# A change to a kernel

A Trainium2 kernel in Tile. Each change is traced through the code before it is run; then its result is given, and at the end why.

## The inputs

From the reference program:

~~~python
D_MODEL = 1024
BATCH = 1
SEQ = 512
DEPTH = 2
GRID_W = 64
CTX_LEN = 256
HEAD_DIM = 64
N_HEADS = D_MODEL // HEAD_DIM
HEADS_A = N_HEADS // 2
HEADS_B = N_HEADS - HEADS_A
GQA_GROUP = 4
KV_A = HEADS_A // GQA_GROUP
KV_B = HEADS_B // GQA_GROUP
WINDOW = 128
Q_BLOCK = 128
HEADS_C = D_MODEL // (2 * HEAD_DIM)
FFN_HIDDEN = ((8 * D_MODEL // 3 + 255) // 256) * 256
ROPE_THETA = 10000.0
EPS = 1e-6
NEG_INF = -1e30
N_EVEN = (DEPTH + 1) // 2
N_ODD = DEPTH // 2
EVEN_IN = (HEADS_A + 2 * KV_A + HEADS_B + 2 * KV_B) * HEAD_DIM
EVEN_OUT = (HEADS_A + HEADS_B) * HEAD_DIM
ODD_IN = 3 * 2 * HEADS_C * HEAD_DIM
ODD_OUT = HEADS_C * 2 * HEAD_DIM
kernel_name = "hybrid_dit_window_axial_diff_prefix"
_drawn_inputs = setup_inputs
def setup_inputs(seed: int = 0) -> dict:
    key = jax.random.key(seed)
    ks = jax.random.split(key, 26)
    f32 = jnp.float32
    def nrm(k, shape, s):
        return jax.random.normal(k, shape, f32) * s
    def gain(k, shape):
        return 1.0 + 0.02 * jax.random.normal(k, shape, f32)
    D, F, d = D_MODEL, FFN_HIDDEN, HEAD_DIM
    return {
        "x": nrm(ks[0], (BATCH, SEQ, D), 1.0),
        "c": nrm(ks[1], (BATCH, D), 1.0),
        "ctx": nrm(ks[2], (BATCH, CTX_LEN, D), 1.0),
        "c_ctx": nrm(ks[3], (D,), 1.0),
        "mod_w": nrm(ks[4], (DEPTH, D, 6 * D), 0.5 * D ** -0.5),
        "mod_b": nrm(ks[5], (DEPTH, 6 * D), 0.02),
        "norm_mix_w": gain(ks[6], (DEPTH, D)),
        "norm_ffn_w": gain(ks[7], (DEPTH, D)),
        "ev_w_in": nrm(ks[8], (N_EVEN, D, EVEN_IN), D ** -0.5),
        "ev_w_out": nrm(ks[9], (N_EVEN, EVEN_OUT, D), EVEN_OUT ** -0.5),
        "ev_qn_a": gain(ks[10], (N_EVEN, d)),
        "ev_kn_a": gain(ks[11], (N_EVEN, d)),
        "ev_qn_b": gain(ks[12], (N_EVEN, d)),
        "ev_kn_b": gain(ks[13], (N_EVEN, d)),
        "ev_sink_a": nrm(ks[14], (N_EVEN, HEADS_A), 0.5),
        "od_w_in": nrm(ks[15], (N_ODD, D, ODD_IN), D ** -0.5),
        "od_w_out": nrm(ks[16], (N_ODD, ODD_OUT, D), ODD_OUT ** -0.5),
        "od_qn": gain(ks[17], (N_ODD, d)),
        "od_kn": gain(ks[18], (N_ODD, d)),
        "od_lq1": nrm(ks[19], (N_ODD, d), 0.1),
        "od_lk1": nrm(ks[20], (N_ODD, d), 0.1),
        "od_lq2": nrm(ks[21], (N_ODD, d), 0.1),
        "od_lk2": nrm(ks[22], (N_ODD, d), 0.1),
        "od_subln": gain(ks[23], (N_ODD, 2 * d)),
        "ffn_w_in": nrm(ks[24], (DEPTH, D, 2 * F), D ** -0.5),
        "ffn_w_out": nrm(ks[25], (DEPTH, F, D), F ** -0.5),
    }
def setup_inputs(seed=0):
    import zlib
    import numpy as np
    out = dict(_drawn_inputs(seed))
    spreads = {}
    factors = {'norm_mix_w': 8.0,
     'norm_ffn_w': 6.625,
     'ev_qn_a': 8.0,
     'ev_kn_a': 8.0,
     'ev_qn_b': 8.0,
     'ev_kn_b': 8.0,
     'ev_sink_a': 8.0,
     'od_qn': 8.0,
     'od_kn': 8.0,
     'od_lq1': 8.0,
     'od_lk1': 8.0,
     'od_lq2': 37.516,
     'od_lk2': 8.0,
     'od_subln': 197.35}
    for name, (base, spread) in spreads.items():
        noise = np.random.default_rng([zlib.crc32(name.encode()), seed]).standard_normal(out[name].shape)
        drawn = base * np.exp(spread * noise) if base else spread * noise
        out[name] = __import__('jax').numpy.asarray(drawn.astype(out[name].dtype))
    for name, factor in factors.items():
        out[name] = (out[name] * factor).astype(out[name].dtype)
    return out
~~~

## The kernel

This version passes the check below. Parts that the changes do not touch are left out, as marked.

~~~python
import math
from contextlib import ExitStack
import numpy as np
import concourse.bass as bass
import concourse.tile as tile
from concourse import mybir
from concourse._compat import with_exitstack
F32 = mybir.dt.float32
F32R = mybir.dt.float32r
BF16 = mybir.dt.bfloat16
AF = mybir.ActivationFunctionType
ALU = mybir.AluOpType
AX = mybir.AxisListType
AP = bass.AP
P = 128
D = 1024
KT = D // P
SEQ = 512
CTX = 256
NT = (SEQ + CTX) // P
NTX = SEQ // P
TOK = SEQ + CTX
HD = 64
FFN = 2816
NF = FFN // P
# ... lines 26 to 29 left out
CTX_FIRST = (4, 5, 0, 1, 2, 3)
# ... lines 31 to 40 left out
    return AP(ap.tensor, ap.offset + step, dims[:-1] + [[2 * step, n // 2], [-step, 2]])
def bc(ap, pos, n):
    dims = [list(d) for d in ap.ap]
    return AP(ap.tensor, ap.offset, dims[:pos] + [[0, n]] + dims[pos:])
def dram_rows(ap, n=P):
    return AP(ap.tensor, ap.offset, [[0, n]] + [list(d) for d in ap.ap])
@with_exitstack
def backbone(es: ExitStack, tc: tile.TileContext, x, c, ctx, c_ctx, mod_w, mod_b, norm_mix_w, norm_ffn_w,
             ev_w_in, ev_w_out, ev_qn_a, ev_kn_a, ev_qn_b, ev_kn_b, ev_sink_a,
             od_w_in, od_w_out, od_qn, od_kn, od_lq1, od_lk1, od_lq2, od_lk2, od_subln,
             ffn_w_in, ffn_w_out, consts, masks, rope, out):
    nc = tc.nc
    PSUM = bass.MemoryType.PSUM
# ... lines 54 to 62 stand in the diff
        marks[ins.ins.engine] = ins.ins
        return ins
    def behind_marks():
        stack = ExitStack()
        for ins in marks.values():
            stack.enter_context(tc.issue_after(ins))
        return stack
    def phase_pool(name, side="left"):
        return tc.tile_pool(name=name, bufs=1, side=side, reuse_waits="tile")
    class Pool:
        def __init__(self, name, side="left"):
            self.cm = phase_pool(name, side)
            self.pool = self.cm.__enter__()
        def close(self):
            self.cm.__exit__(None, None, None)
    def raw_tile(shape, name):
        return keep.tile(shape, F32, name=name, tag="raw", bufs=2)
    def acc_tile(name, n=512, one=None):
        if one is None:
            one = turn["acc"] = 1 - turn["acc"]
        return p_1.tile([P, 512], F32, name=name, tag=f"acc{one}")[:, :n]
    def tr_tile(name, shape, dt=F32, one=None):
        if one is None:
            one = turn["tr"] = 1 - turn["tr"]
        return p_1.tile(shape, dt, name=name, tag=f"tr{one}")
    def f32(ap):
        return ap.bitcast(F32)
# ... lines 90 to 92 left out
    rows = start.pool.tile([48, P], F32, name="rows")
    nc.scalar.dma_start(rows[0:8, :], c.rearrange("o (k p) -> (o k) p", p=P))
    nc.scalar.dma_start(rows[8:16, :], c_ctx.rearrange("(k p) -> k p", p=P))
    nc.scalar.dma_start(rows[16:32, :], norm_mix_w.rearrange("l (k p) -> (l k) p", p=P))
    nc.scalar.dma_start(rows[32:48, :], norm_ffn_w.rearrange("l (k p) -> (l k) p", p=P))
# ... lines 98 to 101 left out
    nc.scalar.copy(identr, ident)
    identb = cp.tile([P, P], BF16, name="identb")
    nc.scalar.copy(identb, ident)
# ... lines 105 to 107 left out
    nc.scalar.copy(maskb, mk)
    neghalf = cp.tile([P, 8], F32, name="neghalf")
    nc.gpsimd.memset(neghalf, -0.5)
    nc.scalar.activation(rows[0:16, :], rows[0:16, :], AF.Silu)
    pcol = tr_tile("pcol", [P, 48])
    nc.tensor.transpose(pcol, rows, ident[0:48, 0:48])
    cols = cp.tile([P, 48], F32, name="cols")
    nc.vector.tensor_copy(cols, pcol)
    pb = tr_tile("pb", [P, 96])
    nc.tensor.transpose(pb, brows, ident[0:96, 0:96])
    bcol = cp.tile([P, 2, 6, KT], F32, name="bcol")
    nc.vector.tensor_copy(bcol.rearrange("p l j k -> p (l j k)"), pb)
    s_pad = cp.tile([P, KT, 32], F32, name="s_pad")
    nc.gpsimd.memset(s_pad, 0.0)
    nc.vector.tensor_copy(s_pad[:, :, 0:2], cols[:, 0:16].rearrange("p (i k) -> p k i", i=2))
# ... lines 123 to 128 left out
    modc = [cp.tile([P, 6, KT, 2], F32, name=f"modc{l}") for l in range(2)]
    aff = [cp.tile([P, 2, KT, 2], F32, name=f"aff{l}") for l in range(2)]
    def mod_chunk(l, part, n, new_tile, pool, bank, wide=None, room=("modr", 1)):
        width, pieces = 256, 2
        c0 = part * D + n * width
        ps = p_1.tile([P, width], F32, name="mod", tag=bank) if wide is None else \
            wide.tile([P, 1024], F32, name="mod", tag="sc")[:, :width]
        kp = KT // pieces
        ws = []
        for pc in range(pieces):
# ... lines 139 to 141 left out
            ws.append(w)
        for i, k in enumerate([*range(kp, KT), *range(kp)]):
            j = i % 4
            nc.tensor.matmul(ps[32 * j:32 * j + 32, :], s_pad[:, k, :], ws[k // kp][:, k % kp, :],
                             start=i < 4, stop=i >= 4, tile_position=(0, 32 * j))
        r = pool.tile([P, width], F32, name="modr", tag=room[0], bufs=room[1])
        nc.scalar.copy(r, ps)
# ... lines 149 to 156 left out
    def mod_chunks_by_pool(chunks, pool):
        width = 256
        all_accs = []
        for l, part, n, streams in chunks:
            c0 = part * D + n * width
            accs = [pool.tile([P, width], F32, name="ma", tag="ma", bufs=4) for _ in range(streams)]
            for pc in range(2):
# ... lines 164 to 166 left out
                for i, acc in reversed(list(enumerate(accs))):
                    pr = pool.tile([P, 4, width], F32, name="modp", tag="mp", bufs=1) if i else w
                    for k in range(4):
                        kk = 8 * i + 4 * pc + k
                        nc.scalar.activation(pr[:, k], w[:, k], AF.Copy, scale=cols[:, kk:kk + 1])
# ... lines 172 to 177 left out
            all_accs.extend(accs)
        ps = tr_tile("modrow", [P, width])
        for j, acc in enumerate(all_accs):
# ... lines 181 to 184 left out
        nc.scalar.copy(r[:32 * m], ps[:32 * m])
        ps = tr_tile("modcol", [P, 2, m])
# ... lines 187 to 193 left out
    def add_mod(l, part, k0, k1, ps, streams):
        mc = modc[l][:, part, k0:k1, 0:streams]
        nc.vector.tensor_tensor(mc, ps, bc(bcol[:, l, part, k0:k1], 2, streams), ALU.add)
        if part in (1, 4):
            f = 0 if part == 1 else 1
            w0 = 16 + 16 * f + 8 * l
            nc.vector.scalar_tensor_tensor(aff[l][:, f, k0:k1, 0:streams], mc, 1.0,
                                           bc(cols[:, w0 + k0:w0 + k1], 2, streams), ALU.add, ALU.mult)
    def gate_row(l, part, i, pool, bank=None):
        ps = tr_tile("gps", [KT, P])
        nc.tensor.transpose(ps, modc[l][:, part, :, i], ident)
        row = small.tile([KT, P], F32, name="grow", tag="grow", bufs=2)
        nc.vector.tensor_copy(row, ps)
        mem = dram.tile([KT, P], F32, name="gmem", tag="gmem", bufs=2)
        nc.sync.dma_start(mem, row)
        g = pool.tile([P, D], F32, name=f"g{i}", tag=f"g{i}")
        nc.sync.dma_start(g, dram_rows(mem.rearrange("k p -> (k p)")))
        return g
# ... lines 212 to 222 left out
    def norm_steps(t, xt, l, f, pool, tags=(("nh", 2), ("nhc", 2)), room=None):
# ... lines 224 to 232 left out
        hi, lo = tile_T(0, t), tile_T(1, t)
# ... lines 234 to 248 left out
        for _ in norm_steps(*args, **kw):
# ... lines 250 to 256 left out
    def unit(pool, views, shape, bufs, name, sub=None, new_tile=raw_tile):
        raw = new_tile(shape, name + "r")
        for dst, src in views(raw):
            nc.sync.dma_start(dst, src)
        if callable(pool):
            hi, lo = pool(shape)
        else:
            p_hi, p_lo = pool if isinstance(pool, tuple) else (pool, pool)
            hi = p_hi.tile(shape, F32R, name=name + "h", tag="whi", bufs=bufs)
            lo = p_lo.tile(shape, F32R, name=name + "l", tag="wlo", bufs=bufs)
# ... lines 267 to 356 left out
    def residual(xt, ps, g, n, pool=None, eng=nc.vector, rb=2):
# ... lines 358 to 360 left out
    def split(pool, src, shape, tag, bufs):
        hi = pool.tile(shape, F32R, name=tag + "h", tag=tag + "h", bufs=bufs)
        lo = pool.tile(shape, F32R, name=tag + "l", tag=tag + "l", bufs=bufs)
# ... lines 364 to 366 left out
    def weights0(b, wp, sub, new_tile=raw_tile):
        qc, kc, vc = ((b * 256, 512 + 64 * b, 640 + 64 * b) if b < 2 else
                      (768 + (b - 2) * 256, 1280 + 64 * (b - 2), 1408 + 64 * (b - 2)))
        ws = []
# ... lines 371 to 417 left out
    def attend0(b, t, state, o_t, sink, negsink, mp):
# ... lines 419 to 438 left out
        for hp in range(2):
# ... lines 440 to 442 left out
            for hh in range(2):
                sc = p_sc.tile([P, 1024], F32, name="sc", tag="sc")
# ... lines 445 to 463 left out
                es_ = small.tile([P, 2], F32, name="es", tag="es")
# ... lines 465 to 511 left out
    def in_proj1(h, tabs, wp, st, wh, qp):
        wc, tb = tabs
        ws = []
# ... lines 515 to 566 left out
    def attend1(h, t, state, o_t, nlam, subln, mp):
# ... lines 568 to 571 left out
        for a in range(2):
            sc = p_sc.tile([P, 1024], F32, name="sc", tag="sc")
# ... lines 574 to 614 left out
    class OutProj:
        def __init__(self, l, units, o_t, xs):
            self.l, self.units, self.ws, self.o_t, self.xs, self.g = l, units, [], o_t, xs, {}
# ... lines 618 to 620 left out
        def weights(self, n=KT, behind=True):
            with behind_marks() if behind else ExitStack():
                self.ws.extend(w for _, w in zip(range(n), self.units))
        def operand(self, t, k0=0, k1=KT):
            ohi, olo = tile_T(0, t), tile_T(1, t)
            if self.l == 0:
                self.xs[t] = load_x(t)
                nc.scalar.copy(ohi, self.o_t[t])
                nc.gpsimd.tensor_sub(olo, self.o_t[t], f32(ohi))
                return
            while k0 < k1:
# ... lines 632 to 636 left out
                nc.scalar.copy(ohi[:, ks], pt)
                nc.vector.tensor_sub(olo[:, ks], pt, f32(ohi[:, ks]))
                k0 += m
            if k1 == KT:
                self.xs[t] = load_x(t, True)
        def some(self, ps, t, n, ks, first, last):
            ohi, olo = tile_T(0, t), tile_T(1, t)
            for k in ks:
                a, b = (z[:, n * 512:(n + 1) * 512] for z in self.ws[k])
                nc.tensor.matmul(ps, ohi[:, k, :], a, start=k == first, stop=False)
                nc.tensor.matmul(ps, ohi[:, k, :], b, start=False, stop=False)
                self.at = nc.tensor.matmul(ps, olo[:, k, :], a, start=False, stop=k == last)
        def begin(self, t, n, bank, ks=range(KT)):
            ps = acc_tile("ops", one=bank)
            self.some(ps, t, n, ks, ks[0], None)
            return ps
        def end(self, ps, t, n, ks, pool=None, add=nc.vector):
            self.some(ps, t, n, ks, None, ks[-1])
            residual(self.xs[t], ps, self.g[0 if t < NTX else 1], n, pool, add, 1)
        def sum(self, t, n, bank=None, pool=None, add=nc.vector, ks=range(KT)):
            ps = acc_tile("ops", one=bank)
            self.some(ps, t, n, ks, ks[0], ks[-1])
            residual(self.xs[t], ps, self.g[0 if t < NTX else 1], n, pool, add, 1)
        def sums(self, t, bank=None, pool=None, add=nc.vector, order=(range(KT), range(KT))):
            for n in range(2):
                self.sum(t, n, bank, pool, add, order[n])
        def last_sums(self, t):
            ohi, olo = tile_T(0, t), tile_T(1, t)
            ps = p_sc.tile([P, 1024], F32, name="ops", tag="sc")
            for k in range(KT):
                for x, j, q in ((ohi, 0, 0), (ohi, 1, 1), (olo, 0, 2)):
                    for n in range(2):
                        c = slice(n * 512, (n + 1) * 512)
                        nc.tensor.matmul(ps[:, c], x[:, k, :], self.ws[k][j][:, c],
                                         start=k == 0 and q == 0, stop=k == KT - 1 and q == 2)
            for n in range(2):
                residual(self.xs[t], ps[:, n * 512:(n + 1) * 512], self.g[0 if t < NTX else 1], n)
    def ffn(l, xs, ntok, wp, fp, done, mods=()):
        n_tok = ntok * P
        segs = [(0, SEQ)] + ([(SEQ, TOK)] if ntok > NTX else [])
        first_segs = segs if ntok > NTX else [(0, SEQ // 2), (SEQ // 2, SEQ)]
        g = None
        wo, hid = [], []
        for p in range(NF // 2):
            def w_in(c0, name):
                res = []
                for u in range(2):
                    def views(raw, u=u):
                        yield raw, ffn_w_in[l, u * 512:(u + 1) * 512, c0:c0 + 256].rearrange(
                            "(j p) n -> p j n", p=P)
                    res.append(unit(wp[0].pool, views, [P, 4, 256], 4, name))
                return res
            wg, wu = w_in(p * 256, "wg"), w_in(FFN + p * 256, "wu")
            for j in range(2):
                def views(raw, j=j):
                    yield raw, ffn_w_out[l, (2 * p + j) * P:(2 * p + j + 1) * P, :]
                wo.append(unit(wp[1].pool, views, [P, D], 4, "wd"))
            def half(j, w, ps, sgs):
                for sg in sgs:
                    for k in range(KT):
                        whi, wlo = (z[:, k % 4, j * P:(j + 1) * P] for z in w[k // 4])
                        for a, b, q in ((whi, 0, 0), (whi, 1, 1), (wlo, 0, 2)):
                            for s0, s1 in sg:
                                nc.tensor.matmul(ps[:, s0:s1], a, cols_T(b, s0, s1)[:, k, :],
                                                 start=k == 0 and q == 0, stop=k == KT - 1 and q == 2)
            def places():
                if ntok > NTX:
                    return [p_sc.tile([P, 1024], F32, name=name, tag="sc")[:, :n_tok] for name in ("pg", "pu")]
                both = p_sc.tile([P, 1024], F32, name="pgu", tag="sc")
                return both[:, :SEQ], both[:, SEQ:]
            ps = []
            if p == 0 and ntok == NTX:
                ps = [places() for j in range(2)]
                for s in first_segs:
                    for j in range(2):
                        for w, z in zip((wg, wu), ps[j]):
                            half(j, w, z, [[s]])
            for j in range(2):
                if not (p == 0 and ntok == NTX):
                    ps.append(places())
                    if p == 0 and j == 0:
                        for s in first_segs:
                            for w, z in zip((wg, wu), ps[j]):
                                half(j, w, z, [[s]])
                    else:
                        for w, z in zip((wg, wu), ps[j]):
                            half(j, w, z, [segs])
                pg, pu = ps[j]
                sg = fp.tile([P, n_tok], F32, name="sg", tag="sg", bufs=1)
                nc.scalar.activation(sg, pg, AF.Silu)
                nc.vector.tensor_mul(pu, sg, pu)
                hid.append(split(fp, pu, [P, n_tok], "hd", 4))
            for i, mod in enumerate(mods[0] if p == 0 and mods else ()):
                mod_chunk(*mod, lambda shape, name: fp.tile(shape, F32, name=name, tag="mw", bufs=2), fp, f"tr{i % 2}", room=("ma", 4))
            if p and mods and mods[p]:
                mod_chunks_by_pool(mods[p], fp)
            if g is None:
                g = [gate_row(l, 5, i, fp) for i in range(2 if ntok > NTX else 1)]
            if p == NF // 2 - 2:
# ... lines 736 to 738 left out
            for t in CTX_FIRST[:ntok] if ntok > NTX else range(ntok):
                for n in range(2):
                    if whole and t == CTX_FIRST[0]:
                        ps = tr_tile("dps", [P, 512])
                    elif whole:
# ... lines 744 to 750 left out
                        nc.tensor.matmul(ps, hh, a, start=j == 0, stop=False)
                        nc.tensor.matmul(ps, hh, b, start=False, stop=False)
                        nc.tensor.matmul(ps, hl, a, start=False, stop=j == nj - 1)
                    residual(xs[t], ps, g[0 if t < NTX else 1], n)
                    if p == NF // 2 - 1:
                        done(t, n)
            wo, hid = [], []
    class Pinned:
        def __init__(self, eng):
            self.eng = eng
        def __getattr__(self, name):
            op = getattr(self.eng, name)
# ... lines 763 to 769 stand in the diff
        pe, dve, act, pool = (Pinned(e) for e in (nc.tensor, nc.vector, nc.scalar, nc.gpsimd))
        sub, add = ALU.subtract, ALU.add
        first_hid = [fp.tile([P, SEQ], F32R, name=f"hd{z}", tag=f"hd{z}", bufs=4) for z in "hl"]
        def load(f):
            raws = []
            for up in range(2):
                raw = fp.tile([P, KT, P], F32, name="wr", tag="wr", bufs=4)
                c0 = up * FFN + f * P
                nc.sync.dma_start(raw, wf[:, c0:c0 + P].rearrange("(j p) n -> p j n", p=P))
                raws.append((raw[:, :half], raw[:, half:]))
            return raws
        def block():
            return [new_blocks(z) for z in "hl"]
        def halves(raw, a=nc.scalar, v=nc.vector):
            hi, lo = block()
            a.copy(hi, raw)
            v.tensor_sub(lo, raw, f32(hi))
            return hi, lo
        def product(out, a, b, start=True, stop=True, eng=pe):
            for k in range(half):
                for x, y, q in ((a[0], b[0], 0), (a[0], b[1], 1), (a[1], b[0], 2)):
                    eng.matmul(out, x[:, k, :], y[:, k, :], start=start and k == 0 and q == 0,
                               stop=stop and k == half - 1 and q == 2)
        b11, b12, b21, b22 = ([hT[z][0][:, k * half:(k + 1) * half, c * cols:(c + 1) * cols] for z in range(2)]
# ... lines 794 to 806 stand in the diff
            yield
            v.tensor_sub(lo, pu, f32(hi))
            hid.append((hi, lo))
        def first_pair():
            ws, ps = [], []
            for f in range(2):
                ws.append([[halves(r) for r in raw] for raw in load(f)])
                ps.append(places())
            for c, bs in enumerate(((b11, b21), (b12, b22))):
# ... lines 816 to 822 stand in the diff
            nc.sync.dma_start(raw, ffn_w_out[l, f * P:(f + 1) * P, :])
            yield
            hi, lo = new_down("h"), new_down("l")
            act.copy(hi, raw)
            wd.append((hi, lo))
            for c in range(2):
                yield
                s = slice(c * 512, (c + 1) * 512)
                dve.tensor_sub(lo[:, s], raw[:, s], f32(hi[:, s]))
        def group(t, n, keep):
            turn["sum"] = (turn["sum"] + 1) % 4
            ps = p_1.tile([P, 512], F32, name="dps", tag=("acc0", "tr0", "acc1", "tr1")[turn["sum"]])
            for j in range(2):
                down_part(ps, hid[j], wd[j], t, n, j == 0, j == 1)
            acc = xs[t][:, n * 512:(n + 1) * 512]
            if keep:
                act.copy(acc, ps)
            yield
            if not keep:
                dve.tensor_add(acc, acc, ps)
# ... lines 843 to 848 left out
        def end(gen):
            for _ in gen:
                pass
        class Context:
            def terms(self):
                self.t1, self.t2, self.t3 = (room() for room in rooms)
                f1, f2 = (raw_tile([P, half, cols], f"tf{i}") for i in range(2))
                f3, f4 = (fp.tile([P, half, cols], F32, name=f"tf{i}", tag="wr", bufs=4) for i in (2, 3))
                for eng, t, terms in ((pool, f3, ((b22[0], b12[0], sub), (None, b22[1], add), (None, b12[1], sub))),
                                      (dve, f1, ((b12[0], b11[0], sub), (None, b12[1], add), (None, b11[1], sub))),
                                      (dve, f2, ((b22[0], f1, sub), (None, b22[1], add))),
                                      (dve, f4, ((b21[0], f2, sub), (None, b21[1], add)))):
                    for a, b, op in terms:
                        eng.tensor_tensor(t, t if a is None else f32(a), f32(b), op)
                self.raws = (f2, f1, f3)
                self.f4 = f4
            def split(self):
                for t, raw in zip((self.t2, self.t1, self.t3), self.raws):
                    act.copy(t[0], raw)
                    dve.tensor_sub(t[1], raw, f32(t[0]))
            def split_last(self):
                self.t4 = b12
# ... lines 871 to 883 stand in the diff
            def sums2(self):
                self.r2 = self.combine(self.r1, self.a11, sub)
            def sums3(self):
# ... lines 887 to 1004 stand in the diff
        ps2 = plain(w2)
        tt.terms()
# ... lines 1007 to 1067 stand in the diff
                done(t, n)
    class Pairs:
        def __init__(self):
            self.new = self.last = None
        def push(self, gen):
            self.flush()
            self.new, self.last = gen, self.new
            next(gen)
            if self.last:
                next(self.last)
        def step(self):
            next(self.new)
            self.flush()
        def flush(self):
            for _ in self.last or ():
                pass
            self.last = None
        def end(self):
            self.flush()
            for _ in self.new:
                pass
    class Staggered:
        def __init__(self):
            self.last = ()
        def push(self, gen):
            next(gen)
            self.flush()
            self.last = gen
        def flush(self):
            for _ in self.last:
                pass
            self.last = ()
    def start_tile(shape, name):
        return start.pool.tile(shape, F32, name=name, tag="mw", bufs=6)
    def start_mod(n):
        for part in range(2):
            mod_chunk(0, part, n, raw_tile if n == 3 and part == 0 else start_tile, start.pool, f"acc{part}", p_sc)
    wp = Pool("mw0", "right")
    xs = {t: load_x(t) for t in CTX_FIRST[:2]}
    start_mod(0)
    start_mod(1)
    xs.update({t: load_x(t) for t in CTX_FIRST[2:]})
    xT = start.pool.tile([P, KT, TOK], F32, name="xT")
    for t in CTX_FIRST:
        h = start.pool.tile([P, D], F32, name="nh", tag="nh", bufs=2)
        ss = small.tile([P, 1], F32, name="nss", tag="nss")
        nc.scalar.activation(h, xs[t], AF.Square, accum_out=ss)
        nc.vector.tensor_scalar(h, xs[t], rsqrt(ss, 1, 1.0 / D, "n"), None, ALU.mult)
        for g in range(2):
# ... lines 1117 to 1119 left out
            nc.scalar.copy(xT[:, 4 * g:4 * g + 4, t * P:(t + 1) * P], pt)
    start_mod(2)
    start_mod(3)
    for k in range(KT):
        for i, (s0, s1) in ((1, (SEQ, TOK)), (0, (0, SEQ))):
            nc.vector.tensor_scalar(xT[:, k, s0:s1], xT[:, k, s0:s1], aff[0][:, 0, k, i:i + 1],
                                    modc[0][:, 0, k, i:i + 1], ALU.mult, ALU.add)
        for s0, s1, ks in ((SEQ, TOK, slice(k - 1, k + 1)), (0, SEQ, slice(k, k + 1))):
            if s0 == 0 or k % 2:
                hi, lo = (cols_T(j, s0, s1)[:, ks, :] for j in range(2))
                nc.scalar.copy(hi, xT[:, ks, s0:s1])
                (nc.gpsimd if s0 else nc.vector).tensor_sub(lo, xT[:, ks, s0:s1], f32(hi))
    mods = [(0, part, n) for part in (2, 3, 4) for n in range(4)]
    ws = weights0(0, wp.pool, None, start_tile)
# ... lines 1134 to 1137 left out
    at = Pool("mix0")
# ... lines 1139 to 1144 left out
    proj = in_proj0(0, ws, tabs, wq.pool, even.pool, wq.pool)
    state = next(proj)
    for _ in proj:
        pass
    o_t = [keep.tile([P, KT, P], F32, name=f"o{t}", tag="xo", bufs=6) for t in range(NT)]
    att = Pairs()
    for b in range(4):
        order = CTX_FIRST if b < 3 else tuple(range(NT))
        att.push(attend0(b, order[0], state, o_t, sink, negsink, at.pool))
        proj = None
        if b < 3:
            if b == 1:
                tables0(1, tabs, wp.pool)
            ws = weights0(b + 1, wp.pool, nc.gpsimd.tensor_sub)
            proj = in_proj0(b + 1, ws, tabs, wq.pool, (even if b % 2 else odd).pool, (wq if b % 2 else odd).pool)
            nxt = next(proj)
        if b == 3:
# ... lines 1162 to 1165 left out
            ws = [Pool("w0u", "right"), Pool("w0d", "right")]
            opa = Pool("opa")
            xs = [None] * NT
            oproj = OutProj(0, out_units([z.pool for z in ws], ev_w_out), o_t, xs)
            oproj.gates(2, opa.pool, 0)
        for t in order:
            for hp in range(2):
                if hp == 1:
                    att.step()
                elif t != order[0]:
# ... lines 1176 to 1180 left out
                if b == 3 and hp == 0 and t == 2:
                    room = [z[:, 0] for z in ctx_room([P, 1, KT, P], F32, "nroom")]
# ... lines 1183 to 1187 left out
                if b == 3 and 2 <= t <= 4:
                    if hp == 0:
                        norm = norm_steps(t - 2, xs[t - 2], 0, 1, None, room=room)
                        next(norm)
                    else:
                        for _ in norm:
                            pass
            if proj:
                with tc.high_priority(60):
                    next(proj)
            for _ in range(MODS0[b] if t % 2 or not proj else 0):
                if mods:
                    mod_chunk(*mods.pop(0), raw_tile, at.pool, "acc0")
        state = nxt
    att.end()
# ... lines 1203 to 1209 left out
    for t in range(3, NT):
        norm_hT(t, xs[t], 0, 1, op.pool)
    op.close()
    fp = Pool("ffn0")
    def done0(t, n):
        if n == 0:
            return
        if t < NTX:
            nc.sync.dma_start(out[0, t * P:(t + 1) * P, :], xs[t])
        norm_hT(t, xs[t], 1, 0, fp.pool, (("mw", 2), ("mp", 1)))
    rest = [(1, part, n, 2 if part < 2 else 1) for part in range(6) for n in range(4)]
    mods = [[(0, 5, n) for n in range(4)]]
    for n in MODS1:
        mods.append(rest[:n])
        rest = rest[n:]
    ffn(0, xs, NT, ws, fp.pool, done0, mods)
    ws[1].close()
    ws[0].close()
# ... lines 1228 to 1234 left out
    fp.close()
    woe = Pool("woe")
    at = Pool("mix1")
# ... lines 1238 to 1243 left out
    def stream():
        for h in range(8):
            proj = in_proj1(h, tabs, wp.pool, states[(7 - h) % 3].pool, wh, at.pool)
            state[h] = next(proj)
            yield from proj
    tiles = stream()
    emitted = 0
    def emit(n):
        nonlocal emitted
        while emitted < min(n, 8 * NT):
            next(tiles)
            emitted += 1
    emit(NT)
    xs = [None] * NTX
    early = []
    def in_ctx_room(shape):
        if not early:
            early.extend(ctx_room([P, 2, D], F32R, "woc"))
        both = early.pop(0)
# ... lines 1263 to 1266 left out
    def units1():
        subs = (by_pieces, by_pieces, by_pieces, by_pieces, None, nc.gpsimd.tensor_sub, None, nc.gpsimd.tensor_sub)
        for k in range(KT):
            def views(raw, k=k):
                yield raw, od_w_out[0, k * P:(k + 1) * P, :]
            yield unit(out_pool(k), views, [P, D], 2 if k < 2 else 4, "wo", subs[k])
    oproj = OutProj(1, units1(), o_t, xs)
    def norm1(t):
        norm_hT(t, xs[t], 1, 1, opa.pool, tags=(("nh", 2), ("nhc", 2)))
    for h in range(8):
        for t in range(NTX):
# ... lines 1278 to 1280 left out
            if h == 6 and t == 3:
                oproj.operand(0, 0, 7)
                ps = oproj.begin(0, 0, 0, range(4))
                with tc.issue_after(oproj.at.ins):
                    next(tiles)
            if h == 7 and t == 0:
# ... lines 1287 to 1292 left out
                w1.append(Pool("w1u", "right"))
# ... lines 1294 to 1296 left out
                with tc.high_priority(-1000):
                    oproj.some(ps, 0, 0, range(4, 7), None, None)
            if h == 7 and t == 1:
                oproj.operand(0, 7, KT)
                oproj.operand(1, 0, 7)
                with tc.high_priority(-1000):
                    oproj.end(ps, 0, 0, [7], opa.pool, nc.gpsimd)
            if h == 7 and t == 2:
                oproj.operand(1, 7, KT)
# ... lines 1306 to 1310 left out
    oproj.operand(2, 7, KT)
    oproj.operand(3)
    norm1(0)
    oproj.sums(1, 0, opa.pool, nc.gpsimd)
    norm1(1)
    oproj.sums(2, 0, opa.pool, nc.gpsimd)
    norm1(2)
    oproj.sums(3, None, None, nc.vector, (range(KT), [4, 5, 6, 7, 0, 1, 2, 3]))
    norm1(3)
    opa.close()
    states[0].close()
    at.close()
    woe.close()
    w1.pop().close()
# ... lines 1325 to 1330 stand in the diff
                rooms.extend(ctx_room([P, 2, KT // 2, SEQ // 2], F32R, "tc"))
# ... lines 1332 to 1342 stand in the diff
def _constants():
    k = np.zeros((P, C_N), np.float32)
    p = np.arange(P)
    k[:, C_ID:C_ID + P] = np.eye(P)
    k[:, C_S2] = p % 32 == 0
    k[:, C_S2 + 1] = p % 32 == 1
    k[:, C_ONE:C_ONE + P] = 1.0
    k[:, C_S4:] = p[:, None] == 32 * np.arange(4)
    t = np.arange(SEQ)
    nf = HD // 4
    inv = np.float32(THETA) ** (-np.arange(nf, dtype=np.float32) / np.float32(nf))
    ang = np.concatenate([(t // GRID_W).astype(np.float32)[:, None] * inv,
                          (t % GRID_W).astype(np.float32)[:, None] * inv], axis=-1).astype(np.float32)
    cos, sin = np.cos(ang), np.sin(ang)
    r = np.empty((SEQ, 2, HD), np.float32)
# ... lines 1358 to 1369 left out
_OUTS = [((1, SEQ, D), "float32")]
def kernel(**inputs):
# ... lines 1372 to 1378 left out
    for name in _INS:
        a = np.ascontiguousarray(inputs[name])
        arrays[f"in_{name}_dram"] = a
        args.append(nc.dram_tensor(f"in_{name}_dram", a.shape, _mybir.dt.from_np(a.dtype), kind="ExternalInput").ap())
    for i, (shape, dtype) in enumerate(_OUTS):
        dt = _mybir.dt.from_np(np.dtype(dtype))
        args.append(nc.dram_tensor(f"out_{i}_dram", shape, dt, kind="ExternalOutput").ap())
# ... lines 1386 to 1390 left out
~~~

## The check

Each version is built for the chip and then run in the instruction-level simulator with its race detector on. The run must end, and the outputs must be finite and agree with the reference within bounds. A version can fail by a data race, a semaphore race, a deadlock, NaN or inf, wrong values, a read of memory that it has not written, or a refusal by the build. The simulator fills memory that was never written with NaN and refuses most reads of bytes that still belong to an earlier tile. Tile gives a tile its slot at its first write; tiles of one tag take their slots in the order in which the code first writes them, while other ready work may be reordered; a deadlock over slots is found when the kernel is built.

## Change 1, to the kernel above

~~~diff
--- before.py
+++ after.py
@@ -54,9 +54,10 @@
     cp = es.enter_context(tc.tile_pool(name="cp", bufs=1))
     keep = es.enter_context(tc.tile_pool(name="keep", bufs=1))
     small = es.enter_context(tc.tile_pool(name="small", bufs=6))
-    p_sc = es.enter_context(tc.tile_pool(name="p_sc", bufs=2, space=PSUM))
     dram = es.enter_context(tc.tile_pool(name="dram", bufs=1, space=bass.MemoryType.DRAM))
     p_1 = es.enter_context(tc.tile_pool(name="p_1", bufs=1, space=PSUM))
+    sc_pool = tc.tile_pool(name="p_sc", bufs=2, space=PSUM, reuse_waits="tile")
+    p_sc = sc_pool.__enter__()
     turn = {"acc": 0, "tr": 0, "sum": 0}
     marks = {}
     def mark(ins):
@@ -763,7 +764,7 @@
             def issue(*args, **kw):
                 return tc.keep_in_program_order(op(*args, **kw))
             return issue
-    def ffn_by_blocks(l, xs, new_blocks, new_down, fp, rooms, done):
+    def ffn_by_blocks(l, xs, p_fb, new_blocks, new_down, fp, rooms, done):
         half = KT // 2
         cols = SEQ // 2
         wf = ffn_w_in[l]
@@ -794,13 +795,12 @@
                               for k in range(2) for c in range(2))
         rows = [[hT[z][0][:, k * half:(k + 1) * half, :SEQ] for z in range(2)] for k in range(2)]
         def places():
-            ps = p_sc.tile([P, 1024], F32, name="pgu", tag="sc")
-            return ps, ps.rearrange("p (r c) -> p r c", c=cols)
+            return [p_fb.tile([P, SEQ], F32, name=n, tag=n) for n in ("pu", "pg")]
         def hidden(ps, a=nc.scalar, v=nc.vector, tiles=None):
             sg = fp.tile([P, SEQ], F32, name="sg", tag="sg", bufs=1)
-            a.activation(sg, ps[:, SEQ:], AF.Silu)
+            a.activation(sg, ps[1], AF.Silu)
             yield
-            pu = ps[:, :SEQ]
+            pu = ps[0]
             hi, lo = tiles or [fp.tile([P, SEQ], F32R, name=f"hd{z}", tag=f"hd{z}", bufs=4) for z in "hl"]
             v.tensor_mul(pu, sg, pu)
             a.copy(hi, pu)
@@ -816,7 +816,8 @@
                 for f in range(2):
                     for up in range(2):
                         for k in range(2):
-                            product(ps[f][1][:, (0 if up else 2) + c], ws[f][up][k], bs[k], k == 0, k == 1, nc.tensor)
+                            product(ps[f][0 if up else 1][:, c * cols:(c + 1) * cols], ws[f][up][k], bs[k],
+                                    k == 0, k == 1, nc.tensor)
             return ps
         def down(f):
             raw = raw_tile([P, D], "wdr")
@@ -871,13 +872,15 @@
                 act.copy(b12[0], self.f4)
                 dve.tensor_sub(b12[1], self.f4, f32(b12[0]))
         tt = Context()
+        todo, made = [], []
         class Weights:
             def __init__(self, f):
                 (self.a11, self.a12), (self.a21, self.a22) = load(f)
-                self.w = []
+                self.w = [None] * 7
             def combine(self, a, b, op):
                 r = fp.tile([P, half, P], F32, name="ws", tag="ws", bufs=4)
-                pool.tensor_tensor(r, a, b, op)
+                for k in range(0, half, 2):
+                    pool.tensor_tensor(r[:, k:k + 2], a[:, k:k + 2], b[:, k:k + 2], op)
                 return r
             def sums1(self):
                 self.r1 = self.combine(self.a21, self.a22, add)
@@ -887,118 +890,164 @@
                 self.r3 = self.combine(self.a11, self.a21, sub)
             def sums4(self):
                 self.r4 = self.combine(self.a12, self.r2, sub)
-            def hi(self):
-                name, eng = (("a11", dve), ("r2", pool), ("r1", pool), ("r3", dve), ("a12", dve),
-                             ("a22", dve), ("r4", dve))[len(self.w)]
-                raw = getattr(self, name)
-                hi, lo = block()
-                act.copy(hi, raw)
-                self.w.append((hi, lo, raw, eng))
-            def lo(self, i):
-                hi, lo, raw, eng = self.w[i]
-                eng.tensor_sub(lo, raw, f32(hi))
-        def by_blocks(w, nxt, after, dn, groups, last):
-            ps, z = places()
-            e, b, a, c = (z[:, i] for i in range(4))
-            q, u, v, ww = (fp.tile([P, cols], F32, name=n, tag=n, bufs=1) for n in "quvw")
-            gen = iter(groups)
-            open_group = []
-            def sum_group():
-                g = next(gen, None)
-                if g is not None:
-                    next(g)
-                    open_group.append(g)
-            def add_group():
-                if open_group:
-                    end(open_group.pop())
-            def hi():
-                if nxt:
-                    nxt.hi()
-            def lo(i):
-                if nxt:
-                    nxt.lo(i)
-            product(a, w.w[0], b11)
-            if nxt:
-                nxt.sums3()
+        def hi():
+            if todo:
+                w, i = todo.pop(0)
+                raw = getattr(w, ("a11", "r2", "r1", "r3", "a12", "a22", "r4")[i])
+                w.w[i] = block()
+                act.copy(w.w[i][0], raw)
+                made.append((w.w[i], raw, i in (1, 2)))
+        def lo():
+            if made:
+                (h, t), raw, by_pool = made.pop(0)
+                if by_pool:
+                    for k in range(0, half, 2):
+                        pool.tensor_sub(t[:, k:k + 2], raw[:, k:k + 2], f32(h)[:, k:k + 2])
+                else:
+                    dve.tensor_sub(t, raw, f32(h))
+        class Tile:
+            def __init__(self, w, four=None):
+                self.w = w.w
+                self.ps = places()
+                (self.e, self.b), (self.a, self.c) = ((p[:, :cols], p[:, cols:]) for p in self.ps)
+                self.q, self.u, self.v, self.s = four or [fp.tile([P, cols], F32, name=n, tag=n, bufs=1) for n in "quvw"]
+            def product(self, i):
+                out = (self.a, self.b, self.c, self.e, self.a, self.e, self.c)[i]
+                product(out, self.w[i], (b11, tt.t2, tt.t1, tt.t3, b21, tt.t4, b22)[i])
+            def after(self, i):
+                e, b, a, c = self.e, self.b, self.a, self.c
+                if i == 0:
+                    act.copy(self.q, a)
+                elif i == 1:
+                    dve.tensor_add(self.u, b, self.q)
+                elif i == 2:
+                    dve.tensor_add(self.v, c, self.u)
+                elif i == 3:
+                    dve.tensor_add(b, e, self.v)
+                    dve.tensor_add(self.s, e, self.u)
+                elif i == 4:
+                    dve.tensor_add(a, a, self.q)
+                elif i == 5:
+                    dve.tensor_add(e, e, self.s)
+                else:
+                    dve.tensor_add(c, c, self.v)
+                    self.rest = hidden(self.ps, act, dve)
+                    next(self.rest)
+        def by_blocks(w, nxt, after, dn, groups, last, early):
+            t = Tile(w)
+            t.product(0)
+            nxt.sums3()
             hi()
             if last:
-                next(last)
-            yield
-            product(b, w.w[1], tt.t2)
-            act.copy(q, a)
+                next(last.rest)
+            t.product(1)
+            t.after(0)
             if last:
-                end(last)
-            lo(0)
+                end(last.rest)
+            lo()
             hi()
-            lo(1)
-            yield
-            product(c, w.w[2], tt.t1)
-            dve.tensor_add(u, b, q)
+            lo()
+            next(groups[0])
+            t.after(1)
             hi()
-            lo(2)
-            yield
-            sum_group()
-            dve.tensor_add(v, c, u)
+            lo()
+            t.product(2)
+            end(groups[0])
             hi()
-            lo(3)
             next(dn)
-            yield
-            product(e, w.w[3], tt.t3)
-            add_group()
+            t.product(3)
+            t.after(2)
+            lo()
+            nxt.sums4()
+            next(groups[1])
+            t.after(3)
             next(dn)
-            if nxt:
-                nxt.sums4()
-            yield
-            sum_group()
-            dve.tensor_add(b, e, v)
-            dve.tensor_add(ww, e, u)
             hi()
-            yield
-            product(a, w.w[4], b21)
-            add_group()
+            t.product(4)
+            end(groups[1])
             end(dn)
-            if after:
-                after.sums1()
-            yield
-            sum_group()
-            dve.tensor_add(a, a, q)
-            lo(4)
+            after.sums1()
+            if early:
+                after.sums2()
+            next(groups[2])
+            t.after(4)
+            lo()
             hi()
-            yield
-            product(e, w.w[5], tt.t4)
-            add_group()
-            lo(5)
-            if after:
+            t.product(5)
+            end(groups[2])
+            lo()
+            if not early:
                 after.sums2()
-            yield
-            product(c, w.w[6], b22)
-            dve.tensor_add(e, e, ww)
+            t.product(6)
+            t.after(5)
             hi()
-            lo(6)
-            yield
-            sum_group()
-            dve.tensor_add(c, c, v)
-            rest = hidden(ps, act, dve)
-            next(rest)
-            yield
-            add_group()
-            yield rest
+            lo()
+            next(groups[3])
+            t.after(6)
+            end(groups[3])
+            return t
+        def last_two(wa, wb, dns, last):
+            a, b = Tile(wa), None
+            res = []
+            order = ((0, 0), (0, 1), (1, 0), (0, 2), (0, 3), (1, 1), (0, 4), (1, 2), (0, 5), (0, 6),
+                     (1, 3), (1, 4), (1, 5), (1, 6))
+            for n, (second, i) in enumerate(order):
+                if second and not b:
+                    four = fp.tile([P, 4, cols], F32, name="quvw", tag="wr", bufs=4)
+                    b = Tile(wb, [four[:, k] for k in range(4)])
+                (b if second else a).product(i)
+                if n == 0:
+                    next(last.rest)
+                    wb.sums3()
+                else:
+                    second, i = order[n - 1]
+                    (b if second else a).after(i)
+                if n == 1:
+                    end(last.rest)
+                lo()
+                hi()
+                if n == 4:
+                    wb.sums4()
+                if n in (1, 2):
+                    next(dns[0])
+                if n == 3:
+                    end(dns[0])
+                    res.append(resumed(0))
+                if n in (4, 5):
+                    next(dns[1])
+                if n == 6:
+                    end(res.pop())
+                if n == 7:
+                    end(dns[1])
+                    res.extend((resumed(1), resumed(2)))
+                if n == 10:
+                    end(res.pop(0))
+                    res.append(resumed(3))
+                if n == 11:
+                    next(a.rest)
+                if n == 12:
+                    end(a.rest)
+            b.after(6)
+            next(b.rest)
+            end(b.rest)
+            for r in res:
+                end(r)
         hid, wd = [], []
         first = first_pair()
         w2 = [[halves(r, act, dve) for r in raw] for raw in load(2)]
-        end(hidden(first[0][0], act, dve, first_hid))
+        end(hidden(first[0], act, dve, first_hid))
         for t in range(NTX):
             nc.sync.dma_start(out[0, t * P:(t + 1) * P, :], xs[t])
         downs = [down(0), down(1)]
         for d in downs:
             next(d)
         w3 = [[halves(r, act, dve) for r in raw] for raw in load(3)]
-        end(hidden(first[1][0], act, dve))
+        end(hidden(first[1], act, dve))
         def plain(ws):
-            ps, _ = places()
+            ps = places()
             for up in range(2):
                 for k in range(2):
-                    product(ps[:, (0 if up else SEQ):][:, :SEQ], ws[up][k], rows[k], k == 0, k == 1)
+                    product(ps[0 if up else 1], ws[up][k], rows[k], k == 0, k == 1)
             return ps
         for d in downs:
             end(d)
@@ -1007,61 +1056,75 @@
         pending = [(t, n) for t in range(NTX) for n in range(2)]
         for t, n in pending[:4]:
             end(group(t, n, True))
-        nxt = Weights(4)
-        after = Weights(5)
+        w4 = Weights(4)
+        w5 = Weights(5)
+        todo.extend((w4, i) for i in range(7))
         end(hidden(ps2, act, dve))
         tt.split()
         ps3 = plain(w3)
-        nxt.sums1()
-        nxt.sums2()
-        nxt.sums3()
+        w4.sums1()
+        w4.sums2()
+        w4.sums3()
         for i in range(5):
-            nxt.hi()
-            nxt.lo(i)
-        nxt.sums4()
+            hi()
+            lo()
+        w4.sums4()
         downs = [down(2), down(3)]
         for d in downs:
             end(d)
-        for t, n in pending[4:]:
-            end(group(t, n, True))
+        rest = hidden(ps3, act, dve)
+        next(rest)
+        end(group(*pending[4], True))
         tt.split_last()
-        end(hidden(ps3, act, dve))
-        for i in range(5, 7):
-            nxt.hi()
-            nxt.lo(i)
-        after.sums1()
-        after.sums2()
+        end(group(*pending[5], True))
+        next(rest)
+        hi()
+        lo()
+        end(group(*pending[6], True))
+        end(rest)
+        hi()
+        lo()
+        end(group(*pending[7], True))
+        w5.sums1()
+        w5.sums2()
         del hid[:2], wd[:2]
         last = None
-        g = None
         def resumed(t):
             xr = raw_tile([P, D], "xr")
             nc.sync.dma_start(xr, out[0, t * P:(t + 1) * P, :])
-            dve.tensor_mul(xs[t], xs[t], g)
-            dve.tensor_add(xs[t], xs[t], xr)
-        for f in range(4, NF):
-            w, nxt = nxt, after
-            after = Weights(f + 2) if f + 2 < NF else None
+            def rest():
+                yield
+                dve.tensor_mul(xs[t], xs[t], g)
+                dve.tensor_add(xs[t], xs[t], xr)
+            return rest()
+        w, nxt = w4, w5
+        for f in range(4, NF - 2):
+            after = Weights(f + 2)
+            if f < NF - 3:
+                todo.extend((nxt, i) for i in range(7))
+            else:
+                todo.extend(((nxt, 0), (nxt, 1), (after, 0), (nxt, 2), (nxt, 3), (after, 1), (nxt, 4), (after, 2),
+                             (nxt, 5), (nxt, 6), (after, 3), (after, 4), (after, 5), (after, 6)))
             d = down(f)
             next(d)
-            some = [] if f >= NF - 2 else [group(*tn, False) for tn in pending[f % 2 * 4:f % 2 * 4 + 4]]
-            if f == NF - 4:
-                g = gate_row(l, 5, 0, fp)
-            for i, rest in enumerate(by_blocks(w, nxt, after, d, some, last)):
-                if f >= NF - 2 and i in (4, 8):
-                    resumed((f - NF + 2) * 2 + (i == 8))
-            last = rest
-            if f % 2 and f < NF - 1:
+            some = [group(*tn, False) for tn in pending[f % 2 * 4:f % 2 * 4 + 4]]
+            last = by_blocks(w, nxt, after, d, some, last, f == NF - 3)
+            w, nxt = nxt, after
+            if f % 2:
                 del hid[:2], wd[:2]
-        end(last)
+        g = gate_row(l, 5, 0, fp)
+        dns = [down(NF - 2), down(NF - 1)]
+        for d in dns:
+            next(d)
+        last_two(w, nxt, dns, last)
         for half_ in range(2):
-            todo = pending[half_ * 4:half_ * 4 + 4]
+            four = pending[half_ * 4:half_ * 4 + 4]
             open_ = [p_1.tile([P, 512], F32, name="dps", tag=("acc0", "tr0", "acc1", "tr1")[i]) for i in range(4)]
             if half_ == 0:
-                for ps, (t, n) in zip(open_, todo):
+                for ps, (t, n) in zip(open_, four):
                     for j in range(3):
                         down_part(ps, hid[j], wd[j], t, n, j == 0, False)
-            for ps, (t, n) in zip(open_, todo):
+            for ps, (t, n) in zip(open_, four):
                 for j in range(3 * (half_ == 0), 4):
                     down_part(ps, hid[j], wd[j], t, n, j == 0, j == 3)
                 residual(xs[t], ps, g, n)
@@ -1325,6 +1388,8 @@
     blocks = Pool("w1b", "right")
     downs = Pool("w1d", "right")
     fp = Pool("ffn1")
+    sc_pool.__exit__(None, None, None)
+    fb_pool = tc.tile_pool(name="p_fb", bufs=2, space=PSUM, reuse_waits="tile")
     def new_room(j):
         if j < 2:
             if not rooms:
@@ -1332,11 +1397,12 @@
             return rooms[j][:, 0], rooms[j][:, 1]
         return [keep.tile([P, KT // 2, SEQ // 2], F32R, name=f"t3{z}", tag="xo", bufs=6) for z in "hl"]
     rooms = []
-    ffn_by_blocks(1, xs, lambda z: blocks.pool.tile([P, KT // 2, P], F32R, name="wb" + z, tag="wb" + z, bufs=9),
+    ffn_by_blocks(1, xs, fb_pool.__enter__(), lambda z: blocks.pool.tile([P, KT // 2, P], F32R, name="wb" + z, tag="wb" + z, bufs=9),
                   lambda z: downs.pool.tile([P, D], F32R, name="wd" + z, tag="wd" + z, bufs=4), fp.pool,
                   [lambda j=j: new_room(j) for j in range(3)],
                   lambda t, n: nc.sync.dma_start(out[0, t * P:(t + 1) * P, n * 512:(n + 1) * 512],
                                                  xs[t][:, n * 512:(n + 1) * 512]))
+    fb_pool.__exit__(None, None, None)
     fp.close()
     downs.close()
     blocks.close()
~~~

### Trace

1. The hunks in order.
 - `p_sc` leaves the exit stack, opens after `p_1` with `reuse_waits="tile"`, and is closed by hand.
 - `ffn_by_blocks` gains `p_fb`. `places()` gives two [P,512] tiles, tags `pu` and `pg`, in place of one [P,1024] `sc` tile.
 - `first_pair` indexes those two tiles.
 - `Weights` loses `hi`/`lo`; queues `todo` and `made` replace them. Pool ops are cut into two pieces.
 - `Tile`, a plain `by_blocks` and `last_two` replace the generator. `last_two` puts four scratch rows in a `wr` tile.
 - The prologue interleaves `hidden(ps3)`, groups and `split_last`. `resumed` becomes a generator, the loop ends at f=19, and `gate_row` moves after it.
 - The tail closes `sc_pool` and opens and closes `p_fb`.

2. PSUM space. `p_1` holds acc0, acc1, tr0 and tr1, one bank each. `p_sc` holds two tiles of 4 KiB, so four banks, total 8. Afterwards `pu` and `pg` at 2 bufs of 2 KiB make four banks again. `p_sc` is the last PSUM pool opened, so its closing is last-in-first-out there. No printed use of `p_sc` follows the close: `places()` now calls `p_fb.tile`. With `reuse_waits="tile"` the new tiles wait on the old ones. Fits.

3. Does the new layout keep the quarters? Old e, b, a, c were columns 0, 256, 512, 768, with pu the first half. Now `(self.e, self.b), (self.a, self.c)` are the halves of ps[0]=pu and ps[1]=pg, and `hidden` reads ps[1] for Silu. `first_pair` with up=1 takes index 0, as 0+c did. Same meaning.

4. Can a start in one half spoil the other? The Trainium skill's PSUM page says a first matmul clears bits, not data, over the whole bank and the quadrants written. e and b share a bank, and so do a and c. Each `product` runs its start-to-stop group without another group in that bank. In `last_two` the interleaved tiles a and b have separate slots. Data left by earlier groups or written by DVE stays. In `first_pair`, c is outermost and each c group is complete before the next. Closed.

5. Overwrites in `Tile`. Product 4 rewrites a after `act.copy(self.q, a)`. Product 5 rewrites e after after(3) read it. Product 6 rewrites c after after(2). In `last_two`, after(order[n-1]) comes behind product n: (0,3) at n=4 writes e while after(0,2) reads c; (1,4) at n=11 writes a while after(1,3) reads e. (0,5) at n=8 follows after(0,3) at n=5; (1,5) at n=12 follows after(1,3) at n=11. No value is lost, and Tile orders the engines.

6. Are weights made before they are read? Prologue: five `hi`/`lo` pairs, `sums4`, then two more, so w4 has 0..6. In `by_blocks` there are seven `hi` and seven `lo`; each `lo` follows its `hi`. For f=4..18 all seven belong to `nxt`; r3 (fourth `hi`) follows `sums3`, r4 (seventh) follows `sums4`.
 At f=19 the seven are w20.0, w20.1, w21.0, w20.2, w20.3, w21.1, w20.4. w21.1 is r2, and `early` runs `sums2` before the sixth `hi`. In `last_two` `hi` makes w21.2, w20.5, w20.6, w21.3, w21.4, w21.5, w21.6 at n=0..6, each `lo` one step later. The reads are at n=7, 8, 9, 10, 11, 12, 13. `sums3` at n=0 precedes r3 at n=3; `sums4` at n=4 precedes r4 at n=6. All present.

7. Could the `wb` slots (9) deadlock? Mid loop the live count peaks at 8 (hi 3: five old, three new). In `last_two` every n frees one and adds one, so 7 stay live. Allocation order equals use order there, so first-write order causes no inversion.

8. `ws` (4): w21.r1 at f=19 takes w20.r1, whose `lo` is the fourth, before `sums1`. w21.r2 takes w20.r2, last read by `sums4`. w21.r3 at n=0 takes w20.r3, whose `lo` was the fifth. w21.r4 at n=4 finds w21.r1 done, `hi` n=0 and `lo` n=1, and w20.r4 too, `hi` n=2 and `lo` n=3. Free each time.

9. `wr` (4): does the scratch `four` fit beside w20's and w21's two raws each? It is [P,4,256] F32, 4 KiB, like the others. Its first write is after(0) of b at n=3. w20's a11/a12 raw was last read by the seventh `lo` in f=19. In the loop Weights(f+2) takes w(f)'s raws, read out one iteration before. w5's load may wait for f4, released by `split_last`, which does not need w5. No cycle.

10. `pu`/`pg` (2): at n=2 tile b is third beside `last` and a. `end(last.rest)` runs at n=1, before it. In `by_blocks` the tile of f-2 has already finished.

11. `hidden` yields twice: after the activation, and after the copy. after(6) takes the first step, `next(last.rest)` the second, `end` the subtraction and append. a.rest is born at n=10, stepped at n=11 and ended at n=12, so `sg` with one buffer is free for b. `hid` at f=6 is [4,5] before `next(groups[0])`, because `end(last.rest)` is earlier. After f=19 it is [18], then 19, 20, 21 are appended; `wd` is [18..21]. The final j=0..3 match.

12. `raw` (2): wdr20 ends at n=3, then xr0; r0 ends at n=6 and wdr21 at n=7, then xr1 and xr2; r1 ends at n=10, then xr3. r2 and r3 are ended after the loop, so all four rows get the gate. The closure's `g` is assigned before `last_two` runs.

13. Are the new operands legal? DVE adds have one PSUM input each. GpSimd pieces `a[:, k:k+2]` with k=0, 2 cover all four blocks and stay in SBUF. The scratch `four[:, k]` is [P,256]. Legal.

14. Forecast: no fault was found. The riskiest new access is the third `pu`/`pg` tile in `last_two`, closed by `end(last.rest)` at n=1; next is the interleaved `todo`, closed by `after.sums2()` under `early`. The remaining doubt is how the builder handles the PSUM pool handover. A pass is expected.

Verdict before the run: it passes the check (chance of passing: 83 in 100).

### Result

The version passed the check. It also gave the right result on a Trainium2 chip.

## Why change 1 passed

A near version deadlocked:

~~~text
DeadlockException: Deadlock detected!
Tile xr_18555 (needed by I-18556, InstDMACopy from kernel.py::1086) is waiting for a slot of tag 'raw' of pool 'keep' (bufs=2); all of that tag's slots are held by wdr_18444, wdr_18446.
If the tiles on a line above must be live at the same time, raise bufs= for their tag or give some of them another tag.
  line 1443, in kernel: with _tile.TileContext(nc, schedule_with_timeline_sim=True) as tc:
~~~

From that version to this one:

~~~diff
--- before.py
+++ after.py
@@ -989,4 +989,5 @@
         def last_two(wa, wb, dns, last):
             a, b = Tile(wa), None
+            res = []
             order = ((0, 0), (0, 1), (1, 0), (0, 2), (0, 3), (1, 1), (0, 4), (1, 2), (0, 5), (0, 6),
                      (1, 3), (1, 4), (1, 5), (1, 6))
@@ -1008,21 +1009,28 @@
                 if n == 4:
                     wb.sums4()
-                if n in (3, 5):
+                if n in (1, 2):
                     next(dns[0])
+                if n == 3:
+                    end(dns[0])
+                    res.append(resumed(0))
+                if n in (4, 5):
+                    next(dns[1])
+                if n == 6:
+                    end(res.pop())
                 if n == 7:
-                    end(dns[0])
-                if n in (6, 8):
-                    next(dns[1])
-                if n == 9:
                     end(dns[1])
+                    res.extend((resumed(1), resumed(2)))
+                if n == 10:
+                    end(res.pop(0))
+                    res.append(resumed(3))
                 if n == 11:
                     next(a.rest)
                 if n == 12:
                     end(a.rest)
-                if n in (4, 10):
-                    resumed(n // 6)
             b.after(6)
             next(b.rest)
             end(b.rest)
+            for r in res:
+                end(r)
         hid, wd = [], []
         first = first_pair()
@@ -1085,6 +1093,9 @@
             xr = raw_tile([P, D], "xr")
             nc.sync.dma_start(xr, out[0, t * P:(t + 1) * P, :])
-            dve.tensor_mul(xs[t], xs[t], g)
-            dve.tensor_add(xs[t], xs[t], xr)
+            def rest():
+                yield
+                dve.tensor_mul(xs[t], xs[t], g)
+                dve.tensor_add(xs[t], xs[t], xr)
+            return rest()
         w, nxt = w4, w5
         for f in range(4, NF - 2):
@@ -1107,6 +1118,4 @@
             next(d)
         last_two(w, nxt, dns, last)
-        resumed(2)
-        resumed(3)
         for half_ in range(2):
             four = pending[half_ * 4:half_ * 4 + 4]
~~~

The easiest place to break is tag `raw` of pool `keep`, with `bufs=2`. Before `last_two`, `for d in dns: next(d)` has loaded both `wdr` tiles, so every slot is held. A `wdr` is done only when its generator ends, with the second `dve.tensor_sub(lo[:, s], ...)`.

In the near version `resumed(0)` stood at n=4, but `dns[0]` got its steps at n=3 and 5 and its end at n=7. `resumed` there also issued `dve.tensor_add(xs[t], xs[t], xr)` at once. `dve` is `Pinned`, which calls `tc.keep_in_program_order`, so that add stood before the subtractions that free `wdr`. The add needs `xr`, `xr` needs a slot, and the slot needs the later subtractions: a cycle. The message names `xr` waiting while two `wdr` tiles hold both slots; that it is `resumed(0)` follows, since any later `xr` is first written only after the first has taken the slot of one `wdr`.

In the passing version `end(dns[0])` comes at n=3, just before `res.append(resumed(0))`. The gate arithmetic now sits behind a `yield` and runs at n=6. `xr1` and `xr2` follow `end(res.pop())` and `end(dns[1])`; `xr3` follows the end of the row-1 generator at n=10. Each third tile comes after its holder's last pinned read. The slot rule comes from the message, the order from the code.

The trace in hindsight. The forecast was right. Step 12 decided it: its sequence of n=3, 6, 7 and 10 recounts exactly, although it does not name the pinned order of `dve` that makes a wrong place fatal.

Step 7 is false in "every n frees one and adds one, so 7 stay live": `todo` holds seven entries on entry to `last_two`, so `hi()` adds only at n=0 to 6. At n=7 to 13 the count falls from 7 to 0. No slot conclusion changes.

Step 2's "the new tiles wait on the old ones" rested on a guess about `reuse_waits="tile"`. The result settles step 14's doubt about the PSUM handover for this version, and the reported chip run gave the right result.

To carry over. When a tile of a full tag is loaded inside a hand-ordered schedule, place the pinned consumers of the load after the last pinned read of the tile whose slot it takes; count the generator's steps to find that read.
